# A change to a kernel

A Trainium2 kernel in Tile. Each change is traced through the code before it is run; then its result is given, and at the end why.

## The inputs

From the reference program:

~~~python
D_MODEL = 1024
BATCH = 1
SEQ = 1024
DEPTH = 2
DEC_BATCH = 1
DEC_SEQ = 32
PAST_LEN = 512
CHUNK = 64
Q_BLOCK = 128
N_EVEN = (DEPTH + 1) // 2
N_ODD = DEPTH // 2
RET_H = 4
RET_D = 128
RET_W = RET_H * RET_D
ROPE_BASE = 10000.0
FOX_H = 8
FOX_D = 64
FOX_W = FOX_H * FOX_D
AB_IN = 4 * RET_W + 3 * FOX_W + FOX_H
AB_OUT = RET_W + FOX_W
S5_GROUP = 16
S5_G = D_MODEL // S5_GROUP
S5_P = 64
DT_MIN = 1e-3
DT_MAX = 1e-1
MEM_LEN = 256
X_H = 4
X_D = D_MODEL // X_H
D_FF = 4 * D_MODEL
EPS = 1e-6
NEG_INF = -1e30
F32 = jnp.float32
kernel_name = 'hybrid_retention_fox_s5_stream_step'
~~~

The reference program's inputs, by name, type and shape:

~~~text
x_prompt: float32 [1, 1024, 1024]
x_sample: float32 [1, 32, 1024]
cache_ret_state: float32 [1, 1, 4, 128, 128]
cache_fox_k: float32 [1, 1, 512, 8, 64]
cache_fox_v: float32 [1, 1, 512, 8, 64]
cache_fox_logf: float32 [1, 1, 512, 8]
state_s5_re: float32 [1, 1, 64, 64]
state_s5_im: float32 [1, 1, 64, 64]
cache_mem_k: float32 [2, 1, 256, 4, 256]
cache_mem_v: float32 [2, 1, 256, 4, 256]
mem_prompt: float32 [1, 256, 1024]
norm_w: float32 [2, 6, 1024]
w_in_ab: float32 [1, 1024, 3592]
b_fox_f: float32 [1, 8]
ret_gn_w: float32 [1, 4, 128]
w_out_ab: float32 [1, 1024, 1024]
w_in_c: float32 [1, 1024, 1024]
s5_lambda_re: float32 [1, 64, 64]
s5_lambda_im: float32 [1, 64, 64]
s5_log_dt: float32 [1, 64]
s5_b_re: float32 [1, 64, 64, 16]
s5_b_im: float32 [1, 64, 64, 16]
s5_c_re: float32 [1, 64, 16, 64]
s5_c_im: float32 [1, 64, 16, 64]
s5_d: float32 [1, 64, 16]
w_glu: float32 [1, 1024, 2048]
mem_norm_w: float32 [2, 1024]
w_xq: float32 [2, 1024, 1024]
w_xk: float32 [2, 1024, 1024]
w_xv: float32 [2, 1024, 1024]
w_xo: float32 [2, 1024, 1024]
w_up: float32 [2, 1024, 4096]
w_down: float32 [2, 4096, 1024]
~~~

## The kernel

This version passes the check below. Parts that the changes do not touch are left out, as marked.

~~~python
from contextlib import ExitStack
import numpy as np
import concourse.bass as bass
from concourse import mybir
from concourse.masks import make_identity
F32 = mybir.dt.float32
F32R = mybir.dt.float32r
AF = mybir.ActivationFunctionType
ALU = mybir.AluOpType
AX = mybir.AxisListType
EPS = 1e-6
NG = (384, 384, 288)
# ... lines 13 to 17 left out
def _body(tc, A, stop=None):
    nc = tc.nc
    MULT, ADD, SUB = ALU.mult, ALU.add, ALU.subtract
    mm = nc.tensor.matmul
    act = nc.scalar.activation
    vtt = nc.vector.tensor_tensor
    gtt = nc.gpsimd.tensor_tensor
    stt = nc.vector.scalar_tensor_tensor
    dma = nc.sync.dma_start
    adma = nc.scalar.dma_start
    es = ExitStack()
    with es:
        pool = lambda name, **kw: es.enter_context(tc.tile_pool(name=name, bufs=1, **kw))
        dr = pool("dr", space=bass.MemoryType.DRAM)
        cp, wp, xp, npl = pool("cp"), pool("wp"), pool("xp"), pool("npl")
        psm = pool("psm", space=bass.MemoryType.PSUM)
        def bank(tag="mm", bufs=3):
            return psm.tile([128, 512], F32, tag=tag, bufs=bufs, name=tag)
        def ba():
            return bank("a", 2)
        def bb():
            return bank("b", 2)
        def bc():
            return bank("c", 1)
        ident = cp.tile([128, 128], F32, name="ident")
        make_identity(nc, ident)
        ones_c = cp.tile([128, 1], F32, name="ones_c")
        nc.vector.memset(ones_c, 1.0)
        mhalf = cp.tile([128, 16], F32, name="mhalf")
        nc.vector.memset(mhalf, -0.5)
# ... lines 48 to 53 stand in the diff
            m = src.shape[-1]
            n = nk * m
            st = wp.tile([128, 1040], F32, tag="wst", bufs=2, name="wst")
            dma(st[:, :n], src.rearrange("p k m -> p (k m)"))
            wh = wp.tile([128, 1040], F32R, tag="wh", bufs=4, name="wh")
            wl = wp.tile([128, 1040], F32R, tag="wl", bufs=4, name="wl")
            act(wh[:, :n], st[:, :n], AF.Copy)
            vtt(wl[:, :n], st[:, :n], wh[:, :n].bitcast(F32), op=SUB)
            return wh, wl
# ... lines 63 to 80 stand in the diff
            if gain is None:
                act(h, src, AF.Copy)
                vtt(l, src, h.bitcast(F32), op=SUB)
# ... lines 84 to 132 stand in the diff
                if not last:
                    h, l = xtile(g, "h"), xtile(g, "l")
# ... lines 135 to 141 stand in the diff
                return lambda g, k: A[f"dbg{p}{g}"][:, k, :]
            return lambda g, k: xs_dram[p][g][k][:, :]
        def xin(g, k):
            return A[f"xin{g}"][:, k, :]
# ... lines 146 to 152 stand in the diff
                mt = npl.tile([128, 384], F32, tag="xr", bufs=4, name="mt")[:, :256]
# ... lines 154 to 162 stand in the diff
                mh.append(xtile(0, "mh")[:, :256])
                ml.append(xtile(0, "ml")[:, :256])
                split_to(mh[k], ml[k], mt, gall[:, 12 + l, k : k + 1])
            for b in range(8):
                wh, wl = wload(A["wxk"][l, b], 8)
                ps = bank()[:, :256]
                for k in range(8):
                    s = slice(k * 128, k * 128 + 128)
                    mm3(ps, wh[:, s], wl[:, s], mh[k], ml[k], k == 0, k == 7)
                o = mp.tile([128, 256], F32, tag="mo", bufs=2, name="mo")
                vtt(o, ps, rrm, op=MULT)
                dma(A["mk"][l, b], o)
            for c in range(4):
                w0 = wload(A["wxv"][l, c, 0], 4)
                w1 = wload(A["wxv"][l, c, 1], 4)
                for t in range(2):
                    ps = bank()[:, :256]
                    for k in range(8):
                        wh, wl = (w0, w1)[k // 4]
# ... lines 182 to 195 left out
        def s5_prepare(sp):
            def st_(n, shape):
                return sp.tile(shape, F32, name=n)
# ... lines 199 to 343 left out
        X = [[], [], []]
        rcol, rrow = [], []
        for g in range(3):
            acc = acc_tile(NG[g])
            for k in range(8):
                xr = npl.tile([128, 384], F32, tag="xr", bufs=4, name="xr")
# ... lines 350 to 354 left out
            rc = rstd_cols(acc, 3, 1.0 / 1024)
# ... lines 356 to 359 left out
            rr = npl.tile([128, 384], F32, tag="rrow", bufs=3, name="rrow")
# ... lines 361 to 363 left out
        mix_dram = [[dr.tile([128, NG[g]], F32, name=f"mix{k}{g}") for g in range(3)] for k in range(4)]
        fq_dram = [dr.tile([128, T], F32, name=f"fq{b}") for b in range(4)]
        sum_dram = dr.tile([2, 8, 1024], F32, name="sumd")
        c8_dram = dr.tile([8, 4, 1024], F32R, name="c8d")
        TT = [(t // 3, t % 3, 128) for t in range(8)] + [(2, 2, 32)]
        def tokmajor(w2, ncol, t, ps):
            g, i, w = TT[t]
            cs = slice(i * 128, i * 128 + w)
            for k in range(8):
                wh, wl = w2[k // 4]
                s = slice((k % 4) * ncol, (k % 4) * ncol + ncol)
                h, l = X[g][k]
# ... lines 376 to 382 stand in the diff
            dma(bf, A["bfox"])
            wv = [[wload(A["wfv"][half, kh], 4) for kh in range(2)] for half in range(2)]
            for half in range(2):
                for t in range(9):
                    g, i, w = TT[t]
                    ps = bank()[:w, :260]
                    tokmajor(wv[half], 260, t, ps)
                    vt = m0.tile([128, 256], F32, tag="vt", bufs=3, name="vt")
                    act(vt[:w], ps[:, :256], AF.Copy, scale=rcol[g][:w, i : i + 1])
                    adma(A["fv"][t * 128 : t * 128 + w, half], vt[:w])
                    stt(zf[:w, t, half * 4 : half * 4 + 4], ps[:, 256:260], rcol[g][:w, i : i + 1], bf[:w, half * 4 : half * 4 + 4], op0=MULT, op1=ADD)
            s5_prepare(s5p)
# ... lines 395 to 430 left out
            crow = m0.tile([8, 1024], F32R, name="crow")
            clow = m0.tile([8, 1024], F32R, name="clow")
            for j, sgn in enumerate((8.0, -8.0)):
                act(crow, cc, AF.Copy, scale=sgn)
                stt(clow, cc, sgn, crow.bitcast(F32), op0=MULT, op1=SUB)
                nc.gpsimd.dma_start(c8_dram[:, 2 * j, :], crow)
                nc.gpsimd.dma_start(c8_dram[:, 2 * j + 1, :], clow)
            ccs = m0.tile([8, 544], F32, name="ccs")
            cumsum(ccs, [(lc[:, t, :], 128) for t in range(4)] + [(lf[:32, 8, :], 32)])
            c8s_dram = dr.tile([8, 2, 544], F32, name="c8sd")
            for j, sgn in enumerate((8.0, -8.0)):
                o = m0.tile([8, 544], F32, tag="c8s", bufs=2, name="c8s")
                nc.vector.tensor_scalar(o, ccs, sgn, None, op0=MULT)
# ... lines 444 to 450 stand in the diff
                for t in range(9):
                    g, i, w = TT[t]
                    ps = bank()[:w, :256]
                    tokmajor(w2, 256, t, ps)
                    act(rv[t][:w, hp * 256 : hp * 256 + 256], ps, AF.Copy, scale=rcol[g][:w, i : i + 1])
            cR = [m1.tile([128, 384], F32, name=f"cR{g}") for g in range(3)]
            sR = [m1.tile([128, 384], F32, name=f"sR{g}") for g in range(3)]
            for g in range(3):
                for tt_, nm in ((cR[g], "rcos"), (sR[g], "rsin")):
                    dma(tt_[:, : NG[g]], A[nm][:, OFF[g] : OFF[g] + NG[g]])
                    gtt(tt_[:, : NG[g]], tt_[:, : NG[g]], rrow[g][:, : NG[g]], op=MULT)
            msk = m1.tile([128, 4, 128], F32, name="msk")
# ... lines 463 to 473 left out
            for h in range(4):
# ... lines 475 to 494 left out
                def chunk(t, S, decay, need_state):
# ... lines 496 to 503 left out
                    if S is not None:
                        qs = m1.tile([128, 128], F32, tag="qs", bufs=2, name="qs")[:, :w]
# ... lines 506 to 508 left out
                    if need_state:
                        pk = ba()[:w, :128]
                        nc.tensor.transpose(pk, k_, ident)
                        kw = m1.tile([128, 128], F32, tag="kw", bufs=2, name="kw")[:w]
# ... lines 513 to 525 left out
                    rs = m1.tile([128, 1], F32, tag="brs", bufs=2, name="brs")
                    nc.vector.tensor_scalar(rs[:w], mv_[:w, 1:2], EPS, None, op0=ADD)
                    gtt(rs[:w], rs[:w], mhalf[:w, 0:1], op=ALU.pow)
                    on = m1.tile([128, 128], F32, tag="on", bufs=2, name="on")[:w]
# ... lines 530 to 532 left out
                    mx = m1.tile([128, 128], F32, tag="mx", bufs=3, name="mx")[:, :w]
# ... lines 534 to 540 left out
                S0 = m1.tile([128, 128], F32, tag="S0", bufs=1, name="S0")
                dma(S0, A["ret0"][:, h, :])
                S = chunk(8, S0, float(np.exp(lg[h] * 32)), True)
                dma(A["rets"][:, h, :], S)
        if stop == "ret":
            return
        M = [[None] * 8 for _ in range(3)]
        for g in range(3):
            for k in range(4, 8):
# ... lines 550 to 558 stand in the diff
            for s in range(2):
                d = {n: m2.tile([128, 1024], F32R, name=f"{n}{s}") for n in ("qa", "ka")}
                d["qb"] = m2.tile([70, 1024], F32R, name=f"qb{s}")
                d["kb"] = m2.tile([70, 1024], F32R, name=f"kb{s}")
                nc.vector.memset(d["qb"][64:70].bitcast(F32), 1.0)
                nc.vector.memset(d["kb"][64:70].bitcast(F32), 1.0)
                d["V"] = m2.tile([128, 8, 65], F32, name=f"V{s}")
                nc.gpsimd.memset(d["V"][:, :, 64:65], 1.0)
                sets.append(d)
            def fox_prep(hd):
                d = sets[hd % 2]
                qa, ka, qb, kb = d["qa"], d["ka"], d["qb"], d["kb"]
                z = m2.tile([128, 1024], F32, tag="z", bufs=2, name="z")
# ... lines 572 to 581 left out
                vtt(kb[0:64], zk, ka[64:128].bitcast(F32), op=SUB)
                nc.gpsimd.dma_start(qb[66:68, :], c8_dram[hd, 0:2, :])
                nc.gpsimd.dma_start(kb[64:66, :], c8_dram[hd, 2:4, :])
            def fox_max(hd):
                d = sets[hd % 2]
                qa, ka, qb, kb = d["qa"], d["ka"], d["qb"], d["kb"]
                mx = m2.tile([128, 8, 4], F32, tag="mx", bufs=2, name="mx")
                nc.gpsimd.memset(mx, -3.0e38)
                for i in range(8):
                    qs = slice(i * 128, i * 128 + 128)
                    for c in range(0, i * 128 + 128, 512):
                        e = min(c + 512, i * 128 + 128)
                        ps = ba()
# ... lines 595 to 601 stand in the diff
                                nc.vector.reduce_max(mx[:, i, c // 512 : c // 512 + 1], ps[:, : e - c - 128], axis=AX.X)
                        else:
                            nc.vector.reduce_max(mx[:, i, c // 512 : c // 512 + 1], ps, axis=AX.X)
                m8 = m2.tile([128, 8], F32, tag="m8", bufs=2, name="m8")
                nc.vector.reduce_max(m8, mx, axis=AX.X)
                pm = ba()[:8, :128]
                nc.tensor.transpose(pm, m8, ident)
                mr = m2.tile([40, 128], F32R, tag="mr", bufs=2, name="mr")
                act(mr[0:8], pm, AF.Copy, scale=-1.0)
                stt(mr[32:40], pm, -1.0, mr[0:8].bitcast(F32), op0=MULT, op1=SUB)
                for j in range(2):
                    nc.gpsimd.dma_start(qb[68 + j : 69 + j, :].rearrange("o (i t) -> o i t", i=8), mr[32 * j : 32 * j + 8, :])
            def fox_out(hd):
# ... lines 615 to 638 left out
                ri = m2.tile([64, 1024], F32, tag="ri", bufs=1, name="ri")
                dma(ri, sum_dram[1, hd : hd + 1, :].to_broadcast([64, 1024]))
                om = m2.tile([128, 1024], F32, tag="om", bufs=1, name="om")[r0 : r0 + 64]
                vtt(om, ou[0:64], ri, op=MULT)
                for g in range(3):
                    cs = slice(OFF[g], min(OFF[g] + 384, 1024))
                    h, l = (v[r0 : r0 + 64, : cs.stop - cs.start] for v in M[g][4 + hd // 2])
                    act(h, om[:, cs], AF.Copy)
                    gtt(l, om[:, cs], h.bitcast(F32), op=SUB)
            fox_prep(0)
            fox_max(0)
            for hd in range(8):
                if hd < 7:
# ... lines 652 to 658 stand in the diff
            qs = m3.tile([66, 8, 32], F32, name="qsm")
            nc.vector.memset(qs[64:66], 1.0)
            for b in range(4):
                dma(qs[0:64, 2 * b : 2 * b + 2, :], fq_dram[b][:, 1024:1056].rearrange("(h d) t -> d h t", h=2))
            dma(qs[65:66, :, :], c8s_dram[:, 0, 512:544])
            msk4 = m3.tile([128, 32], F32, name="msk4")
            dma(msk4, A["cmasks"])
            os_ = m3.tile([32, 8, 64], F32, name="os")
            for hb in range(2):
                ks = m3.tile([66, 4, 544], F32, tag="ks", bufs=1, name="ks")
# ... lines 669 to 678 left out
                mx = m3.tile([128, 4], F32, tag="smx", bufs=2, name="smx")
# ... lines 680 to 710 left out
        for g in range(3):
            for k in range(4):
                xr = npl.tile([128, 384], F32, tag="xr", bufs=4, name="xr")
                dma(xr[:, : NG[g]], mix_dram[k][g][:, :])
                h, l = xtile(g, "h"), xtile(g, "l")
                split_to(h, l, xr[:, : NG[g]])
                M[g][k] = (h, l)
        if stop == "fox":
            for g in range(3):
                for k in range(8):
                    h, l = M[g][k]
                    o = npl.tile([128, 384], F32, tag="xr", bufs=4, name="dbg")
                    vtt(o[:, : NG[g]], h.bitcast(F32), l.bitcast(F32), op=ADD)
                    dma(xfin(g, k), o[:, : NG[g]])
# ... lines 725 to 756 stand in the diff
                    mvh = ca.tile([128, 2, 256], F32R, tag="mvh", bufs=1, name="mvh")
                    mvl = ca.tile([128, 2, 256], F32R, tag="mvl", bufs=1, name="mvl")
                    f = ca.tile([128, 2, 256], F32, tag="mf", bufs=1, name="mf")
                    dma(f, A["mk"][l, 2 * hd : 2 * hd + 2].rearrange("b p m -> p b m"))
                    split_to(mkh, mkl, f)
                    f = ca.tile([128, 2, 256], F32, tag="mf", bufs=1, name="mf")
                    dma(f, A["mv"][l, :, hd * 256 : hd * 256 + 256].rearrange("(t p) d -> p t d", p=128))
                    split_to(mvh, mvl, f)
                    sk = ca.tile([128, 2, 256], F32, tag="sk", bufs=1, name="sk")
                    dma(sk, A["cmk"][l, hd])
                    sv = ca.tile([128, 2, 256], F32, tag="sv", bufs=1, name="sv")
                    dma(sv, A["cmv"][l, hd])
# ... lines 769 to 796 stand in the diff
                        ptl = ca.tile([128, 2, 384], F32R, tag="ptl", bufs=2, name="ptl")
                        O[g][2 * hd] = (xtile(g, "oh") if hd > 1 else otile(g), xtile(g, "ol") if hd > 1 else otile(g))
                        O[g][2 * hd + 1] = (xtile(g, "oh") if hd > 1 else otile(g), xtile(g, "ol") if hd > 1 else otile(g))
                        for t in range(nt):
                            cs = slice(t * 128, t * 128 + 128)
                            ps = ba()[:, :256]
                            for k in range(2):
                                qh, ql, _ = Q[g][k]
# ... lines 805 to 811 stand in the diff
                            act(pth[:, :, cs], pt, AF.Copy)
                            vtt(ptl[:, :, cs], pt, pth[:, :, cs].bitcast(F32), op=SUB)
                        if g == 2:
# ... lines 815 to 821 stand in the diff
                                nc.tensor.transpose(pt[:, m], p[:, m * 128 : m * 128 + 128], ident[:32, :32])
                            act(pst, pt, AF.Copy)
                        for dv in range(2):
                            ds_ = slice(dv * 128, dv * 128 + 128)
                            ps = ba()
                            for m in range(2):
                                mm3(ps[:, :n], mvh[:, m, ds_], mvl[:, m, ds_], pth[:, m, :n], ptl[:, m, :n], m == 0, m == 1)
                            oh, ol = O[g][2 * hd + dv]
                            act(oh[:, :n], ps[:, :n], AF.Copy)
                            vtt(ol[:, :n], ps[:, :n], oh[:, :n].bitcast(F32), op=SUB)
                            if g == 2:
                                ps = bc()
                                for m in range(2):
# ... lines 835 to 854 stand in the diff
                    H[g][b] = (h, lo)
                gemm(4, lambda b: wload(A["wup"][l, 4 * c + b], 8), lambda g, k: X[g][k], evac_up, 4)
                ws = [wload(A["wdn"][l, c, s], 4) for s in range(4)]
                for g in range(3):
                    acc = acc_tile(NG[g]) if c == 7 else None
                    for o in range(8):
                        wh, wl = ws[o // 2]
# ... lines 862 to 898 stand in the diff
            dma(x0s, A["s5x0s"])
            so = sp.tile([128, 64, 2], F32, name="so")
            uts = {}
            def evac_u(b, g, ps):
                if g == 0:
# ... lines 904 to 911 stand in the diff
                for j in range(8):
                    dma(U[16 * j : 16 * j + 16], Ud[f][:, j, :].rearrange("(g c) n -> c g n", c=16))
                Gm = sp.tile([128, 8, 128], F32, tag="Gm", bufs=1, name="Gm")
                nc.gpsimd.dma_start(Gm, g_dram[f][:, :, :])
                Hm = sp.tile([128, 8, 128], F32, tag="Hm", bufs=1, name="Hm")
                nc.gpsimd.dma_start(Hm, h_dram[f].rearrange("p g a n -> p (g a) n"))
                Tm = sp.tile([128, 8, 128], F32, tag="Tm", bufs=1, name="Tm")
                nc.gpsimd.dma_start(Tm, t_dram[:, 8 * f : 8 * f + 8, :])
                gs = slice(4 * f, 4 * f + 4)
                ET = sp.tile([128, 2, 4, 132], F32, tag="ET", bufs=2, name="ET")
                nc.gpsimd.dma_start(ET, e_dram[f][:, :, :, :])
                p1 = sp.tile([128, 2, 4, 132], F32, tag="p1", bufs=1, name="p1")
                p2 = sp.tile([128, 2, 4, 132], F32, tag="p2", bufs=1, name="p2")
# ... lines 925 to 953 left out
                for par in range(2):
                    rows = slice(64 * par, 64 * par + 64)
                    vtt(Xp[0:64, :, par, 1:133], VC[rows, 0], p2[rows, 1], op=SUB)
                    vtt(Xp[64:128, :, par, 1:133], VC[rows, 1], p2[rows, 0], op=ADD)
                xg = Xp.rearrange("p g a n -> p (g a) n")
                act(so[:, 8 * f : 8 * f + 8, 0], xg[:, :, 128], AF.Copy)
                act(so[:, 8 * f : 8 * f + 8, 1], xg[:, :, 132], AF.Copy)
                nc.vector.tensor_copy(xg[:, :, 128], x0s[:, 8 * f : 8 * f + 8])
                yt = sp.tile([128, 8, 132], F32, tag="yt", bufs=1, name="yt")
                for gl in range(0, 8, 2):
                    ps = bb()[:, :264].rearrange("p (g n) -> p g n", g=2)
                    for i in range(2):
                        mm(ps[:, i], Tm[:, gl + i, :], U[:, gl + i, :], start=True, stop=False)
                        mm(ps[:, i], Hm[:, gl + i, :], xg[:, gl + i, 0:132], start=False, stop=True)
                    act(yt[:, gl : gl + 2, :], ps, AF.Copy)
# ... lines 969 to 975 stand in the diff
                yf = sp.tile([128, 8, 132], F32, tag="yf", bufs=1, name="yf")
                dma(yf, Yd[f][:, :, :])
                for g in range(3):
                    n = NG[g]
                    src = yf[:, :, 48 * g : 48 * g + n // 8].rearrange("p j c -> p c j")
                    h, l = xtile(g, "h"), xtile(g, "l")
                    hv, lv = (v.rearrange("p (c j) -> p c j", j=8) for v in (h, l))
                    act(hv, src, AF.Copy)
                    vtt(lv, src, hv.bitcast(F32), op=SUB)
                    G[g][f] = (h, l)
        if stop == "s5":
            for g in range(3):
                for k in range(8):
                    h, l = G[g][k]
                    o = npl.tile([128, 384], F32, tag="xr", bufs=4, name="dbg")
# ... lines 991 to 1011 stand in the diff
def _wtok(w, ncol):
    return np.ascontiguousarray(w.reshape(2, 4, 128, -1, ncol).transpose(3, 0, 2, 1, 4))
def _consts():
    f = np.float32
    half = 64
    inv = (10000.0 ** (-np.arange(half) / half)).astype(f)
# ... lines 1018 to 1024 left out
    same = (i[None, :] // 64) == (i[:, None] // 64)
# ... lines 1026 to 1041 left out
def _layin(I):
    I = {k: np.asarray(v) for k, v in I.items()}
    c = np.ascontiguousarray
    D = {}
# ... lines 1046 to 1067 left out
    D["foxv"] = c(I["cache_fox_v"][0, 0].reshape(4, 128, 8, 64).transpose(1, 0, 2, 3))
    D["foxlogf"] = c(I["cache_fox_logf"][0, 0].reshape(4, 128, 8).transpose(1, 0, 2))
    D["cmk"] = c(I["cache_mem_k"][:, 0].reshape(2, 256, 4, 2, 128).transpose(0, 2, 4, 3, 1))
    D["cmv"] = c(I["cache_mem_v"][:, 0].reshape(2, 2, 128, 4, 256).transpose(0, 3, 2, 1, 4))
    def pairs(a):
        return c(np.asarray(a).reshape(32, 2, 64, *a.shape[2:]).transpose(1, 2, 0, *range(3, a.ndim + 1)).reshape(128, 32, *a.shape[2:]))
    D["s5lre"], D["s5lim"] = pairs(I["s5_lambda_re"][0]), pairs(I["s5_lambda_im"][0])
    D["s5ldt"] = pairs(np.broadcast_to(I["s5_log_dt"][0][:, None], (64, 64)))
    D["s5br"], D["s5bi"] = pairs(I["s5_b_re"][0]), pairs(I["s5_b_im"][0])
    D["s5cr"], D["s5ci"] = (pairs(I[n][0].transpose(0, 2, 1)) for n in ("s5_c_re", "s5_c_im"))
    D["s5d"] = c(np.broadcast_to(I["s5_d"][0].reshape(32, 2, 1, 16), (32, 2, 16, 16)).transpose(1, 2, 0, 3).reshape(32, 32, 16))
    D["s5x0p"] = np.stack([pairs(I["state_s5_re"][0, 0]), pairs(I["state_s5_im"][0, 0])], 1)
    D["s5x0s"] = np.concatenate([I["state_s5_re"][0, 0].T, I["state_s5_im"][0, 0].T])
    D["winc"] = _wblk(I["w_in_c"][0])
    wg = _wblk(I["w_glu"][0])
    D["wglu"] = np.stack([wg[:8], wg[8:]], 1).reshape(16, 128, 8, 128)
    D.update(_consts())
    return {k: np.ascontiguousarray(v, dtype=np.float32) for k, v in D.items()}
_OUTS = {
    "y0": (128, 8, 384), "y1": (128, 8, 384), "y2": (128, 8, 288),
    "retp": (128, 4, 128), "rets": (128, 4, 128),
    "fk": (4, 128, T), "fv": (T, 2, 256), "logf": (128, 9, 8),
    "s5st": (128, 64, 2),
    "mk": (2, 8, 128, 256), "mv": (2, 256, 1024),
}
def _layout(R):
    y = np.concatenate([R["y0"], R["y1"], R["y2"]], 2).transpose(1, 0, 2).reshape(1024, T).T
    c = np.ascontiguousarray
    fk = R["fk"].reshape(512, T).T.reshape(T, 8, 64)
    fv = R["fv"].reshape(T, 8, 64)
    lf = R["logf"].transpose(1, 0, 2).reshape(1152, 8)
# ... lines 1099 to 1122 left out
~~~

## The check

Each version is built for the chip and then run in the instruction-level simulator with its race detector on. The run must end, and the outputs must be finite and agree with the reference within bounds. A version can fail by a data race, a semaphore race, a deadlock, NaN or inf, wrong values, a read of memory that it has not written, or a refusal by the build. The simulator fills memory that was never written with NaN and refuses most reads of bytes that still belong to an earlier tile. Tile gives a tile its slot at its first write; tiles of one tag take their slots in the order in which the code first writes them, while other ready work may be reordered; a deadlock over slots is found when the kernel is built.

## Change 1, to the kernel above

~~~diff
--- before.py
+++ after.py
@@ -48,6 +48,8 @@
         gall = cp.tile([128, 14, 8], F32, name="gall")
         dma(gall, A["gall"])
         yp = [None]
+        D1, D2, D3, D4 = 1, 1, 4, 4
+        HP = 300
         def xtile(g, kind):
             return xp.tile([128, NG[g]], F32R, tag="xc" if g == 2 else "xab", bufs=16 if g == 2 else 32, name=f"x{kind}")
         def wload(src, nk):
@@ -63,18 +65,31 @@
         def mm3(ps, lh, ll, rh, rl, start, stop):
             mm(ps, lh, rh, start=start, stop=False)
             mm(ps, lh, rl, start=False, stop=False)
-            mm(ps, ll, rh, start=False, stop=stop)
-        def gemm(nblk, load, rhs, evac, gran, done=None):
+            return mm(ps, ll, rh, start=False, stop=stop)
+        held, NOSYNC = [], mybir.DependencyInfo(mybir.DependencyClass.NoSync, mybir.DependencyReason.DATA)
+        def queue_after(ins, blocks):
+            held.append([ins.ins, blocks])
+        def block_done(last):
+            for h in list(held):
+                h[1] -= 1
+                if h[1] == 0:
+                    tc.add_manual_dep(h[0], last.ins.name, NOSYNC, reason="queue_after")
+                    held.remove(h)
+        def gemm(nblk, load, rhs, evac, gran, done=None, post=None, bank=lambda b: bank()):
             for q in range(0, nblk, gran):
                 ws = [load(b) for b in range(q, min(q + gran, nblk))]
                 for g in range(3):
                     xs = [rhs(g, k) for k in range(8)]
                     for i, (wh, wl) in enumerate(ws):
-                        ps = bank()[:, : NG[g]]
+                        ps = bank(q + i)[:, : NG[g]]
                         for k in range(8):
                             s = slice(k * 128, k * 128 + 128)
-                            mm3(ps, wh[:, s], wl[:, s], xs[k][0], xs[k][1], k == 0, k == 7)
-                        evac(q + i, g, ps)
+                            last = mm3(ps, wh[:, s], wl[:, s], xs[k][0], xs[k][1], k == 0, k == 7)
+                        block_done(last)
+                        with tc.high_priority(offset=HP):
+                            evac(q + i, g, ps)
+                        if post is not None:
+                            post(q + i, g)
                     if done is not None and q + gran >= nblk:
                         done(g)
         def split_to(h, l, src, gain=None):
@@ -84,49 +99,65 @@
             else:
                 act(h, src, AF.Copy, scale=gain)
                 stt(l, src, gain, h.bitcast(F32), op0=MULT, op1=SUB)
-        def rstd_cols(acc, nt, scale, half=False):
-            ps = bc()
+        def rstd_cols(acc, nt, scale, half=False, after=0, r=None, tag="rc", ps=None):
+            ps = bc() if ps is None else ps
             for t in range(nt):
-                mm(ps[:, t : t + 1], acc[:, t * 128 : t * 128 + 128], ones_c, start=True, stop=True)
+                m = mm(ps[:, t : t + 1], acc[:, t * 128 : t * 128 + 128], ones_c, start=True, stop=True)
+                if after:
+                    queue_after(m, after)
             ms = npl.tile([128, 4], F32, tag="ms", bufs=4, name="ms")
-            nc.vector.tensor_scalar(ms[:, :nt], ps[:, :nt], scale, EPS, op0=MULT, op1=ADD)
-            rc = npl.tile([128, 4], F32, tag="rc", bufs=4, name="rc")
+            if r is None:
+                nc.vector.tensor_scalar(ms[:, :nt], ps[:, :nt], scale, EPS, op0=MULT, op1=ADD)
+            else:
+                r2 = npl.tile([128, 4], F32, tag="r2", bufs=3, name="r2")
+                gtt(r2[:, :nt], r[:, :nt], r[:, :nt], op=MULT)
+                stt(ms[:, :nt], ps[:, :nt], scale, r2[:, :nt], op0=MULT, op1=MULT)
+                vtt(ms[:, :nt], ms[:, :nt], r2[:, :nt], op=MULT)
+                nc.vector.tensor_scalar(ms[:, :nt], ms[:, :nt], EPS, None, op0=ADD)
+            rc = npl.tile([128, 4], F32, tag=tag, bufs=4 if tag == "rc" else 6, name=tag)
             gtt(rc[:, :nt], ms[:, :nt], mhalf[:, :nt], op=ALU.pow)
+            if r is not None:
+                gtt(rc[:, :nt], rc[:, :nt], r2[:, :nt], op=MULT)
             if half:
                 nc.vector.tensor_scalar(rc[:, :nt], rc[:, :nt], 0.5, None, op0=MULT)
             return rc
-        def bcast_rows(rc, nt):
+        def bcast_rows(rc, nt, after=0):
             ps = bb()
             for t in range(nt):
-                mm(ps[:, t * 128 : t * 128 + 128], rc[:, t : t + 1].to_broadcast([128, 128]), ident, start=True, stop=True)
+                m = mm(ps[:, t * 128 : t * 128 + 128], rc[:, t : t + 1].to_broadcast([128, 128]), ident, start=True, stop=True)
+                if after:
+                    queue_after(m, after)
             return ps
-        def acc_tile(n):
-            a = npl.tile([128, 384], F32, tag="acc", bufs=3, name="acc")
+        def acc_tile(n, tag="acc"):
+            a = npl.tile([128, 384], F32, tag=tag, bufs=2, name="acc")
             if n < 384:
                 nc.gpsimd.memset(a[:, n:384], 0.0)
             return a
-        def sumsq(acc, src, n, first, tag="tmp", bufs=3):
+        def sumsq(acc, src, n, first, tag="sqb"):
             if first:
                 act(acc[:, :n], src, AF.Square)
             else:
-                sq = npl.tile([128, 384], F32, tag=tag, bufs=bufs, name="sq")
+                sq = npl.tile([128, 384], F32, tag=tag, bufs=2, name="sq")
                 act(sq[:, :n], src, AF.Square)
                 gtt(acc[:, :n], acc[:, :n], sq[:, :n], op=ADD)
-        def prenorm_rows(acc):
-            rc = rstd_cols(acc, 3, 1.0 / 1024)
-            ps = bcast_rows(rc, 3)
+        def prenorm(acc, row):
+            rc = rstd_cols(acc, 3, 1.0 / 1024, after=D3, tag="rc" if row else "rx", ps=ba())
+            if not row:
+                return rc
+            ps = bcast_rows(rc, 3, after=D4)
             rr = npl.tile([128, 384], F32, tag="rrow", bufs=3, name="rrow")
             act(rr, ps[:, :384], AF.Copy)
             return rr
-        def update(g, ys, acc, gpost, xres, xout, last=False, scale=1.0 / 1024, half=False):
+        def update(g, ys, acc, gpost, xres, xout, last=False, row=False, scale=1.0 / 1024, half=False, r=None):
             n = NG[g]
-            ps = bcast_rows(rstd_cols(acc, 3, scale, half), 3)
+            d1, d2 = (0, 0) if last else (D1, D2)
+            ps = bcast_rows(rstd_cols(acc, 3, scale, half, after=d1, r=r), 3, after=d2)
             X = []
-            acc2 = None if last else acc_tile(n)
+            acc2 = None if last else acc_tile(n, "acc2")
             for k in range(8):
                 xr = npl.tile([128, 384], F32, tag="xr", bufs=4, name="xr")
                 dma(xr[:, :n], xres(g, k))
-                t = yp[0].tile([128, 384], F32, tag="upd", bufs=5, name="upd")[:, :n]
+                t = yp[0].tile([128, 384], F32, tag="upd", bufs=4, name="upd")[:, :n]
                 stt(t, ys[k], gall[:, gpost, k : k + 1], ps[:, :n], op0=MULT, op1=MULT)
                 vtt(t, t, xr[:, :n], op=ADD)
                 dma(xout(g, k), t)
@@ -135,7 +166,7 @@
                     split_to(h, l, t, gall[:, gpost + 1, k : k + 1])
                     X.append((h, l))
                     sumsq(acc2, t, n, k == 0)
-            return X, (None if last else prenorm_rows(acc2))
+            return X, (None if last else prenorm(acc2, row))
         xs_dram = [[[dr.tile([128, NG[g]], F32, name=f"xs{p}{g}{k}") for k in range(8)] for g in range(3)] for p in range(5)]
         def xscr(p):
             if f"dbg{p}0" in A:
@@ -146,7 +177,7 @@
         def xfin(g, k):
             return A[f"y{g}"][:, k, :]
         rcm = cp.tile([128, 2], F32, name="rcm")
-        rrm = cp.tile([128, 256], F32, name="rrm")
+        rrm_dram = dr.tile([128, 256], F32, name="rrmd")
         def memory_scale():
             acc = acc_tile(256)
             for k in range(8):
@@ -154,9 +185,13 @@
                 dma(mt, A["memt"][:, k, :])
                 sumsq(acc, mt, 256, k == 0)
             nc.vector.tensor_copy(rcm, rstd_cols(acc, 2, 1.0 / 1024)[:, :2])
+            rrm = npl.tile([128, 384], F32, tag="xr", bufs=4, name="rrm")[:, :256]
             act(rrm, bcast_rows(rcm, 2)[:, :256], AF.Copy)
+            dma(rrm_dram[:, :], rrm)
         def memory(l, mp):
             mh, ml = [], []
+            rrm = mp.tile([128, 256], F32, name="rrm")
+            dma(rrm, rrm_dram[:, :])
             for k in range(8):
                 mt = mp.tile([128, 256], F32, tag="mt", bufs=2, name="mt")
                 dma(mt, A["memt"][:, k, :])
@@ -376,7 +411,7 @@
                 mm(ps, h[:, cs], wh[:, s], start=k == 0, stop=False)
                 mm(ps, l[:, cs], wh[:, s], start=False, stop=False)
                 mm(ps, h[:, cs], wl[:, s], start=False, stop=k == 7)
-        with tc.tile_pool(name="m0", bufs=1) as m0, tc.tile_pool(name="s5p", bufs=1) as s5p:
+        with tc.tile_pool(name="m0", bufs=1, reuse_waits="tile") as m0, tc.tile_pool(name="s5p", bufs=1, reuse_waits="tile") as s5p:
             zf = m0.tile([128, 9, 8], F32, name="zf")
             nc.vector.memset(zf, 0.0)
             bf = m0.tile([128, 8], F32, name="bf")
@@ -444,7 +479,7 @@
                 dma(c8s_dram[:, j, :], o)
         if stop == "fproj":
             return
-        with tc.tile_pool(name="m1", bufs=1) as m1:
+        with tc.tile_pool(name="m1", bufs=1, reuse_waits="tile") as m1:
             rv = [m1.tile([128, 512], F32, name=f"rv{t}") for t in range(9)]
             for hp in range(2):
                 w2 = [wload(A["wrv"][hp, kh], 4) for kh in range(2)]
@@ -550,9 +585,9 @@
                 M[g][k] = (xtile(g, "h"), xtile(g, "l"))
                 for v in M[g][k]:
                     nc.gpsimd.memset(v[:, 0:2].bitcast(F32), 0.0)
-        memp = tc.tile_pool(name="memp", bufs=1)
+        memp = tc.tile_pool(name="memp", bufs=1, reuse_waits="tile")
         mp = memp.__enter__()
-        with tc.tile_pool(name="m2", bufs=1) as m2:
+        with tc.tile_pool(name="m2", bufs=1, reuse_waits="tile") as m2:
             mskq = m2.tile([128, 128], F32, name="mskq")
             dma(mskq, A["cmask"])
             sets = []
@@ -595,7 +630,7 @@
                         mm(ps[:, : e - c], qa[:, qs], ka[:, c:e], start=True, stop=False)
                         mm(ps[:, : e - c], qb[0:68, qs], kb[0:68, c:e], start=False, stop=True)
                         if e == i * 128 + 128:
-                            scr = m2.tile([128, 128], F32, tag="scr", bufs=2, name="scr")
+                            scr = m2.tile([128, 128], F32, tag="scr", bufs=1, name="scr")
                             nc.vector.tensor_tensor_reduce(out=scr, in0=ps[:, e - c - 128 : e - c], in1=mskq, scale=1.0, scalar=-3.0e38,
                                                            op0=ADD, op1=ALU.max, accum_out=mx[:, i, 2:3])
                             if e - c > 128:
@@ -652,7 +687,7 @@
                     fox_prep(hd + 1)
                     fox_max(hd + 1)
                 fox_out(hd)
-        with tc.tile_pool(name="m3", bufs=1) as m3:
+        with tc.tile_pool(name="m3", bufs=1, reuse_waits="tile") as m3:
             Vs = m3.tile([128, 5, 8, 64], F32, name="Vs")
             dma(Vs[:, 0:4], A["foxv"])
             dma(Vs[:32, 4], A["fv"][1024:1056].rearrange("p a (h d) -> p (a h) d", h=4))
@@ -725,32 +760,33 @@
             return
         def ytile(g):
             return yp[0].tile([128, NG[g]], F32, tag="yc" if g == 2 else "yab", bufs=8 if g == 2 else 16, name="y")
-        def proj_out(nblk, load, rhs, evac_y, gpost, xres, xout, gran=4, **kw):
+        def proj_out(nblk, load, rhs, evac_y, gpost, xres, xout, gran=4, gk={}, **kw):
             Y = [[ytile(g) for _ in range(8)] for g in range(3)]
             out, acc = [None] * 3, [None] * 3
             def evac(b, g, ps):
                 if b == nblk - gran:
                     acc[g] = acc_tile(NG[g])
                     for k in range(b * 8 // nblk):
-                        sumsq(acc[g], Y[g][k], NG[g], k == 0, "sqa", 2)
+                        sumsq(acc[g], Y[g][k], NG[g], k == 0, "sqa")
                 k = evac_y(Y, b, g, ps)
                 if b >= nblk - gran and k is not None:
-                    sumsq(acc[g], Y[g][k], NG[g], k == 0, "sqa", 2)
+                    sumsq(acc[g], Y[g][k], NG[g], k == 0, "sqa")
             def done(g):
                 out[g] = update(g, Y[g], acc[g], gpost, xres, xout, **kw)
-            gemm(nblk, load, rhs, evac, gran, done)
+            gemm(nblk, load, rhs, evac, gran, done, **gk)
             return [o[0] for o in out], [o[1] for o in out]
         def evac_copy(Y, b, g, ps):
             act(Y[g][b], ps, AF.Copy)
             return b
-        with tc.tile_pool(name="yp0", bufs=1) as yp[0]:
-            X, rrow = proj_out(8, lambda b: wload(A["wout"][b], 8), lambda g, k: M[g][k], evac_copy, 1, xin, xscr(0))
+        with tc.tile_pool(name="yp0", bufs=1, reuse_waits="tile") as yp[0]:
+            X, rx = proj_out(8, lambda b: wload(A["wout"][b], 8), lambda g, k: M[g][k], evac_copy, 1, xin, xscr(0))
         if stop == "mix0":
             return
-        def cross(l, X, rrow, pin, pout):
+        def cross(l, X, rx):
             gi = l * 6
-            with tc.tile_pool(name=f"ca{l}", bufs=1) as ca:
+            with tc.tile_pool(name=f"ca{l}", bufs=1, reuse_waits="tile") as ca:
                 O = [[None] * 8 for _ in range(3)]
+                rs, nrs = {}, {}
                 for hd in range(4):
                     mkh = ca.tile([128, 2, 256], F32R, tag="mkh", bufs=1, name="mkh")
                     mkl = ca.tile([128, 2, 256], F32R, tag="mkl", bufs=1, name="mkl")
@@ -769,28 +805,28 @@
                     Q = [[None, None] for _ in range(3)]
                     def evac_q(b, g, ps):
                         n = NG[g]
-                        q = npl.tile([128, 384], F32, tag="tmp", bufs=3, name="q")[:, :n]
-                        vtt(q, ps, rrow[g][:, :n], op=MULT)
                         h = ca.tile([128, 384], F32R, tag="qh", bufs=4, name="qh")[:, :n]
                         lo = ca.tile([128, 384], F32R, tag="ql", bufs=4, name="ql")[:, :n]
-                        act(h, q, AF.Copy)
-                        gtt(lo, q, h.bitcast(F32), op=SUB)
+                        act(h, ps, AF.Copy)
+                        vtt(lo, ps, h.bitcast(F32), op=SUB)
                         if g == 2:
-                            qs = ca.tile([128, 32], F32, tag="qsm", bufs=4, name="qsm")
-                            nc.gpsimd.tensor_copy(qs, q[:, 256:288])
+                            qs = ca.tile([128, 32], F32, tag="qsm", bufs=2, name="qsm")
+                            act(qs, ps[:, 256:288], AF.Copy)
                         Q[g][b] = (h, lo, qs if g == 2 else None)
-                        if b == 1:
-                            attend(g)
-                    def softmax(ps, w):
+                    def softmax(ps, w, r, nr):
                         mx = ca.tile([128, 4], F32, tag="mx", bufs=3, name="mx")[:w]
                         nc.vector.reduce_max(mx[:, 0:1], ps, axis=AX.X)
-                        nc.vector.tensor_scalar(mx[:, 1:2], mx[:, 0:1], -1.0 / 16, None, op0=MULT)
+                        vtt(mx[:, 1:2], mx[:, 0:1], nr, op=MULT)
                         p = ca.tile([128, 256], F32, tag="p", bufs=2, name="p")[:w]
-                        act(p, ps, AF.Exp, scale=1.0 / 16, bias=mx[:, 1:2], accum_out=mx[:, 2:3])
+                        act(p, ps, AF.Exp, scale=r, bias=mx[:, 1:2], accum_out=mx[:, 2:3])
                         nc.vector.reciprocal(mx[:, 3:4], mx[:, 2:3])
                         nc.gpsimd.tensor_scalar(p, p, mx[:, 3:4], 1.0, op0=MULT, op1=MULT)
                         return p
                     def attend(g):
+                        if hd == 0:
+                            for d, c in ((rs, 1.0 / 16), (nrs, -1.0 / 16)):
+                                d[g] = ca.tile([128, 4], F32, name=f"rs{g}{c > 0}")
+                                nc.vector.tensor_scalar(d[g][:, :3], rx[g][:, :3], c, None, op0=MULT)
                         nt = 2 if g == 2 else 3
                         n = nt * 128
                         pth = ca.tile([128, 2, 384], F32R, tag="pth", bufs=2, name="pth")
@@ -805,7 +841,7 @@
                                 mm(ps, qh[:, cs], mkh[:, k], start=k == 0, stop=False)
                                 mm(ps, ql[:, cs], mkh[:, k], start=False, stop=False)
                                 mm(ps, qh[:, cs], mkl[:, k], start=False, stop=k == 1)
-                            p = softmax(ps, 128)
+                            p = softmax(ps, 128, rs[g][:, t : t + 1], nrs[g][:, t : t + 1])
                             pt = bb()[:, :256].rearrange("p (m t) -> p m t", m=2)
                             for m in range(2):
                                 nc.tensor.transpose(pt[:, m], p[:, m * 128 : m * 128 + 128], ident)
@@ -815,7 +851,7 @@
                             ps = ba()[:32, :256]
                             for k in range(2):
                                 mm(ps, Q[g][k][2], sk[:, k], start=k == 0, stop=k == 1)
-                            p = softmax(ps, 32)
+                            p = softmax(ps, 32, rs[g][:32, 2:3], nrs[g][:32, 2:3])
                             pt = bb()[:, :64].rearrange("p (m t) -> p m t", m=2)
                             pst = ca.tile([128, 2, 32], F32, tag="pst", bufs=1, name="pst")
                             for m in range(2):
@@ -835,20 +871,20 @@
                                     mm(ps[:, :32], sv[:, m, ds_], pst[:, m], start=m == 0, stop=m == 1)
                                 act(oh[:, 256:288], ps[:, :32], AF.Copy)
                                 vtt(ol[:, 256:288], ps[:, :32], oh[:, 256:288].bitcast(F32), op=SUB)
-                    gemm(2, lambda b: wload(A["wxq"][l, 2 * hd + b], 8), lambda g, k: X[g][k], evac_q, 2)
+                    gemm(2, lambda b: wload(A["wxq"][l, 2 * hd + b], 8), lambda g, k: X[g][k], evac_q, 2, attend)
             return O
         hid = [None]
         def otile(g):
             return hid[0].tile([128, NG[g]], F32R, tag="hc" if g == 2 else "hab", bufs=8 if g == 2 else 16, name="ho")
-        def mlp(l, X, rrow, Y, done):
+        def mlp(l, X, Y, done):
             gi = l * 6
             for c in range(8):
                 H = [[None] * 4 for _ in range(3)]
                 def evac_up(b, g, ps):
                     n = NG[g]
-                    t = npl.tile([128, 384], F32, tag="tmp", bufs=3, name="u")[:, :n]
-                    vtt(t, ps, rrow[g][:, :n], op=MULT)
-                    stt(t, t, 0.0, t, op0=ALU.max, op1=MULT)
+                    t = npl.tile([128, 384], F32, tag="tmp", bufs=2, name="u")[:, :n]
+                    act(t, ps, AF.Relu)
+                    vtt(t, t, t, op=MULT)
                     h, lo = otile(g), otile(g)
                     act(h, t, AF.Copy)
                     gtt(lo, t, h.bitcast(F32), op=SUB)
@@ -862,37 +898,39 @@
                         ps = bank()[:, : NG[g]]
                         for k in range(4):
                             s = slice(k * 256 + (o % 2) * 128, k * 256 + (o % 2) * 128 + 128)
-                            mm3(ps, wh[:, s], wl[:, s], H[g][k][0], H[g][k][1], k == 0, k == 3)
+                            last = mm3(ps, wh[:, s], wl[:, s], H[g][k][0], H[g][k][1], k == 0, k == 3)
+                        if o % 2:
+                            block_done(last)
                         if c == 0:
                             act(Y[g][o], ps, AF.Copy)
                         else:
                             vtt(Y[g][o], Y[g][o], ps, op=ADD)
                         if c == 7:
-                            sumsq(acc, Y[g][o], NG[g], o == 0, "sqa", 2)
+                            sumsq(acc, Y[g][o], NG[g], o == 0, "sqa")
                     if c == 7:
                         done(g, acc)
-        def cross_mlp(l, X, rrow, p, last):
+        def cross_mlp(l, X, rx, p, last):
             gi = l * 6
-            with tc.tile_pool(name=f"hid{l}", bufs=1) as hid[0]:
-                O = cross(l, X, rrow, xscr(p), None)
-                with tc.tile_pool(name=f"yp{l}", bufs=1) as yp[0]:
-                    X, rrow = proj_out(8, lambda b: wload(A["wxo"][l, b], 8), lambda g, k: O[g][k], evac_copy, gi + 3, xscr(p), xscr(p + 1))
+            with tc.tile_pool(name=f"hid{l}", bufs=1, reuse_waits="tile") as hid[0]:
+                O = cross(l, X, rx)
+                with tc.tile_pool(name=f"yp{l}", bufs=1, reuse_waits="tile") as yp[0]:
+                    X, rx = proj_out(8, lambda b: wload(A["wxo"][l, b], 8), lambda g, k: O[g][k], evac_copy, gi + 3, xscr(p), xscr(p + 1))
                     if stop == f"cross{l}":
                         return None
                     Y = [[ytile(g) for _ in range(8)] for g in range(3)]
                     out = [None] * 3
                     def done(g, acc):
-                        out[g] = update(g, Y[g], acc, gi + 5, xscr(p + 1), xfin if last else xscr(p + 2), last=last)
-                    mlp(l, X, rrow, Y, done)
+                        out[g] = update(g, Y[g], acc, gi + 5, xscr(p + 1), xfin if last else xscr(p + 2), last=last, row=True, r=rx[g])
+                    mlp(l, X, Y, done)
             return [o[0] for o in out], [o[1] for o in out]
-        r = cross_mlp(0, X, rrow, 0, False)
+        r = cross_mlp(0, X, rx, 0, False)
         if r is None or stop == "mlp0":
             return
         X, rrow = r
         Yd = [dr.tile([128, 8, 132], F32, name=f"yd{f}") for f in range(8)]
         Ud = [dr.tile([128, 8, 132], F32, name=f"ud{f}") for f in range(8)]
         G = [[None] * 8 for _ in range(3)]
-        with tc.tile_pool(name="s5", bufs=1) as sp:
+        with tc.tile_pool(name="s5", bufs=1, reuse_waits="tile") as sp:
             x0p = sp.tile([128, 2, 32], F32, name="x0p")
             dma(x0p, A["s5x0p"])
             x0s = sp.tile([128, 64], F32, name="x0s")
@@ -904,8 +942,6 @@
                     uts[b] = sp.tile([128, 8, 132], F32, tag="u", bufs=2, name="u")
                 n = NG[g]
                 vtt(uts[b][:, :, 48 * g : 48 * g + n // 8], ps.rearrange("p (c j) -> p j c", j=8), rrow[g][:, :n].rearrange("p (c j) -> p j c", j=8), op=MULT)
-                if g == 2:
-                    s5_block(b, uts.pop(b))
             def s5_block(f, u):
                 adma(Ud[f][:, :, :], u)
                 U = sp.tile([128, 8, 132], F32, tag="U", bufs=2, name="U")
@@ -969,7 +1005,7 @@
                 for j in range(8):
                     adma(Yd[f][:, j, :].rearrange("(g c) n -> c g n", c=16), yt[16 * j : 16 * j + 16])
             X_ = X
-            gemm(8, lambda b: wload(A["winc"][b], 8), lambda g, k: X_[g][k], evac_u, 2)
+            gemm(8, lambda b: wload(A["winc"][b], 8), lambda g, k: X_[g][k], evac_u, 2, post=lambda b, g: s5_block(b, uts.pop(b)) if g == 2 else None)
             dma(A["s5st"], so)
             memory(1, sp)
             for f in range(8):
@@ -991,21 +1027,22 @@
                     vtt(o[:, : NG[g]], h.bitcast(F32), l.bitcast(F32), op=ADD)
                     dma(xfin(g, k), o[:, : NG[g]])
             return
-        with tc.tile_pool(name="glu", bufs=1) as yp[0]:
-            held = {}
+        with tc.tile_pool(name="glu", bufs=1, reuse_waits="tile") as yp[0]:
+            glu_a = {}
             def evac_glu(Y, b, g, ps):
                 n = NG[g]
                 if b % 2 == 0:
-                    held[g] = ps
+                    glu_a[g] = ps
                     return
-                t = npl.tile([128, 384], F32, tag="tmp", bufs=3, name="th")[:, :n]
+                t = yp[0].tile([128, 384], F32, tag="th", bufs=3, name="th")[:, :n]
                 act(t, ps, AF.Tanh, scale=0.5)
-                stt(Y[g][b // 2], t, 1.0, held.pop(g), op0=ADD, op1=MULT)
+                stt(Y[g][b // 2], t, 1.0, glu_a.pop(g), op0=ADD, op1=MULT)
                 return b // 2
-            X, rrow = proj_out(16, lambda b: wload(A["wglu"][b], 8), lambda g, k: G[g][k], evac_glu, 7, xscr(2), xscr(3), scale=0.25 / 1024, half=True)
+            X, rx = proj_out(16, lambda b: wload(A["wglu"][b], 8), lambda g, k: G[g][k], evac_glu, 7, xscr(2), xscr(3), scale=0.25 / 1024, half=True,
+                             gk={"bank": lambda b: ba() if b % 2 else bank()})
         if stop == "mix1":
             return
-        cross_mlp(1, X, rrow, 3, True)
+        cross_mlp(1, X, rx, 3, True)
 def _wblk(w):
     k, m = w.shape
     return np.ascontiguousarray(w.reshape(k // 128, 128, m // 128, 128).transpose(2, 1, 0, 3))
~~~

### Trace

1. Hunks in order.
- Constants `D1..D4 = 1, 1, 4, 4`, `HP`.
- `mm3` returns its last matmul; `held`, `queue_after`, `block_done` add NoSync PE edges; `gemm` gains `post`, `bank`, `high_priority`.
- `rstd_cols`: `after`, `r`, `ps`, tags `r2` (3), `rx` (6). `acc` 3→2, new `acc2` (2), `sqb` (2), `upd` 5→4; `prenorm` takes PSUM tag `a`.
- `rrm` goes through `rrm_dram`.
- `reuse_waits="tile"` on the inner pools; `scr` 2→1.
- `cross`: row scale moves into `softmax` through `rs`/`nrs`; `qsm` 4→2; `attend` becomes `done`.
- `mlp`: Relu then square, `tmp` 3→2, `block_done` on odd `o`; `update` gets `r=rx[g]`.
- `s5_block` moves to `post`; GLU uses tag `th` and bank `a` for odd `b`.

2. Edge direction. `tc.add_manual_dep(h[0], last.ins.name, ...)` either makes the held matmul follow the block's `last`, or the reverse. If the reverse, the edge agrees with trace order and no cycle forms. The name `queue_after` and `block_done` counting later blocks point to the first reading, so that is the one traced: held `m` issues after a later block's final matmul.

3. `proj_out` with `wout`, nblk 8, gran 4. In q=4, `done(0)` runs `update(0)`: its `rstd_cols` (bank `c`) and `bcast_rows` (bank `b`) matmuls wait 1 block, that is g=1, b=4. That block needs a `mm` bank, `ws` and `M[1]`; none comes from `update(0)`. Its evac takes `acc[1]`, the second of 2 slots, while `acc[0]` is still held. `acc[2]` needs `acc[0]`'s slot, freed by the matmul after (g1,b4). No cycle. The prenorm matmuls of g=0 wait 4 blocks: (g1,b4..b7), which do not read `rx[0]`.

4. Crossing into the next gemm. `update(2)`'s two matmul sets wait for `cross` hd0 block (g0,b0), which reads `X[0]` and `wxq` weights. `X[0]` is produced by `update(0)`. The weights need `wh` slots freed after (g2,b4) and (g2,b5). Prenorm of g=2 waits 4 blocks: (g0,b0), (g0,b1), (g1,b0), (g1,b1). `attend(0)` is traced between them and calls `ba()`. Is tag `a` exhausted? Prenorm's `ps=ba()` is written first in code, and tiles of a tag are first written in code order, so `attend(0)`'s `ps = ba()[:, :256]` can only be written after prenorm(2)'s matmul, hence after (g1,b1)'s last matmul. That block needs a `mm` bank: three slots, (g1,b0) third, (g1,b1) reuses (g0,b0)'s bank, freed by `evac_q`, which needs `qh`/`ql` slot 1 of 4. The four evacs fill exactly the four `qh` slots, and the matmul of (g1,b1) needs only the first evac. Then prenorm(2) runs, then `attend(0)`, which frees `qh` for (g2,b0). The chain closes, provided the `ca` pool can be written.

5. Pool entry. `ca0` opens after `yp0` closes and may reuse its bytes. `evac_q` of (g0,b0) writes `qh` in `ca`; if it had to wait for `yp0` tiles of `update(2)`, these depend on matmuls held only until (g0,b0)'s `last`, not its evac, and on `xc` slots. `update(2)`'s `xtile` slots come from `M[2]`, released after (g2,b7). `upd` readers (`sumsq`, `split_to`) do not depend on prenorm(2). No cycle. The meaning of `reuse_waits="tile"` is not printed.

6. `wxo` into `mlp`. Prenorm(2) (row False) waits for up blocks (g0,b0..b3), then frees its `a` bank; `rx[2]` is read only at c=7. `rx` tiles: 3 from `wout`, 3 from `wxo0` fill 6 slots; the GLU's three reuse those released in `cross(0)` (read at hd 0).

7. `mlp` c=7. `update(0)`'s matmuls wait for (g1,o=1); `acc` for g=1 is slot 2, and `Y[1]` adds free the banks. Prenorm(0) with `row=True`: both its `rstd_cols` and `bcast_rows` wait for (g1,o=7); data order rstd then bcast holds. That `bb()` is written before `update(1)`'s `bb()`, held to (g2,o=1): consistent. `acc2` for g=2 needs prenorm(0) done: yes. `update(2)` waits for `winc` (g0,b0), whose evac reads `rrow[0]`, made after (g1,o=7). Prenorm(1) waits (g2,o=7). Prenorm(2) waits `winc` (g0,b0),(g0,b1),(g1,b0),(g1,b1); (g1,b1) needs (g0,b0)'s evac, which writes `u` in `sp`, waiting at worst on `update(2)`, released by (g0,b0). `rrow[2]` is needed at (g2,b0), later. The old `rrow` tiles of the first phase are long released. With `last`, `d1, d2 = (0, 0)` and no prenorm, so nothing is left in `held` at the end.

8. GLU, nblk 16, gran 4, q=12. Even `b` uses `mm`, odd uses `a`. `done(0)`: prenorm's `ps=ba()` is written in code before block (g1,b13)'s `ba()`. Prenorm's matmuls are queued after 4 blocks: (g1,b12), (g1,b13), (g1,b14), (g1,b15). So the tile P of tag `a` is first written after `last` of (g1,b15). The tiles of (g1,b13) and (g1,b15) share tag `a` and are written later in code, so their first writes follow P's. Cycle: P's first write waits for `last` of (g1,b15); (g1,b15)'s first matmul writes an `a` tile that must be first written after P; `last` follows that first matmul in its accumulation. Neither can go first. In step 3 and 7 the four blocks used tag `mm`, which is why no such loop formed; in step 4 `attend`'s `a` tiles lay off the path to the fourth block. Here `gk={"bank": lambda b: ba() if b % 2 else bank()}` puts the block itself on tag `a`. Under the reading of step 2 this is a deadlock found at build.

9. Could the edge point the other way? Then `last` would wait for `m`, which precedes it in trace; the names `queue_after(m, after)` and the exemption `(0, 0) if last` (no later blocks exist after g=2) fit both readings, but the signature `from_inst, to_inst.name` beside "adds a NoSync edge to `ins` from each instruction the block traces" for issue-after means "from" is the waiter. So `h[0]` waits on `last`, and step 8 stands.

10. Values, briefly. MLP: true y = r²·Y; mean y² = r⁴·mean Y²; `ms = ps·scale·r2·r2 + EPS`, `rc·r2` gives the factor on Y. Correct. Softmax: `exp(r/16·s − r/16·max)`, r > 0; the sample tokens are columns 256:288 of g=2, partitions 0:32 of column 2, matching `rs[g][:32, 2:3]`. `acc_tile` zeroes `n:384`, so columns `:3` of `rx[2]`, the ones read, are fully written. `act(h, ps)`, `vtt(lo, ps, h)` have one PSUM input each; `gtt` operands `r`, `r2`, `rc` are SBUF. `rrm_dram` is written by `memory_scale` before `memory` reads it, as `rrm` was; the calls are left out.

11. Forecast. Values and operands hold, and the edges of steps 3 to 7 close. The GLU's last group forms a cycle between the held prenorm write on tag `a` and blocks b13/b15 on the same tag; it rests on the edge direction and first-write order, and would appear at build, before any run.

Verdict before the run: it deadlocks (chance of passing: 35 in 100).

### Result

The version deadlocked.

~~~text
DeadlockException: Deadlock detected!
Tile mm_22728 (needed by I-22729, InstMatmult from kernel.py::66) is waiting for a slot of tag 'mm' (without tag= or offset=, a tile's tag is its name) of pool 'psm' (bufs=3); all of that tag's slots are held by mm_22401, mm_22474, mm_22654.
Tile wh_22940 (needed by I-22942, InstActivation from kernel.py::62) is waiting for a slot of tag 'wh' (without tag= or offset=, a tile's tag is its name) of pool 'wp' (bufs=4); all of that tag's slots are held by wh_22132, wh_22138, wh_22144, wh_22934.
Tile xr_22594 (needed by I-22595, InstDMACopy from kernel.py::159) is waiting for a slot of tag 'xr' (without tag= or offset=, a tile's tag is its name) of pool 'npl' (bufs=4); all of that tag's slots are held by xr_22544, xr_22555, xr_22568, xr_22581.
Tile wst_23405 (needed by I-23406, InstDMACopy from kernel.py::59) is waiting for a slot of tag 'wst' (without tag= or offset=, a tile's tag is its name) of pool 'wp' (bufs=2); all of that tag's slots are held by wst_22938, wst_23399.
If the tiles on a line above must be live at the same time, raise bufs= for their tag or give some of them another tag.
  line 1156, in kernel: with tile.TileContext(nc) as tc:
~~~

## Trying a fix

Step 8 found it. Spacing 73 and 74 makes mm_22401 and mm_22474 the g=1 blocks b12 and b14, mm_22654 the g=2 block b12, mm_22728 its b14; xr_22594 is update(1), k=4. A repair must take prenorm's held write off tag `a`.

~~~diff
--- before.py
+++ after.py
@@ -142,5 +142,5 @@
                 gtt(acc[:, :n], acc[:, :n], sq[:, :n], op=ADD)
         def prenorm(acc, row):
-            rc = rstd_cols(acc, 3, 1.0 / 1024, after=D3, tag="rc" if row else "rx", ps=ba())
+            rc = rstd_cols(acc, 3, 1.0 / 1024, after=D3, tag="rc" if row else "rx")
             if not row:
                 return rc
~~~

Prenorm now writes tag `c`, which no block counted by `D3` uses, so b13 and b15 can take their `a` banks. The new risk is that `c` has one slot. The next `bc()` calls, in the following `update` or in `attend(2)`, come after the fourth counted block in the code, so their order agrees with the edge. Left-out `s5_block` lines also run after it. A second fault behind this one, in pools or values, remains possible. Chance of passing: 83 in 100.

The patched version passed the check.

The pass confirms that moving `prenorm`'s held write off tag `a` opens the cycle, but nothing about a chip, where the patched version was not run. The fault is cured. `prenorm` gives up its two-bank tag and shares the one bank of `c` with `update`. "A repair must take prenorm's held write off tag `a`" is too strong: moving the odd GLU blocks to another tag also breaks this pair.

## Why change 1 failed

The deciding rule is Tile's: tiles of one tag are first written in code order, and a manual edge that holds back the first of them holds back all later ones. Before the change these lines were protected twice. No edge tied a norm's matmul to a later block, and `gemm` took every block's bank from `mm`, while `prenorm`'s column sums used `c`.

On a chip. The build stops while the instructions are being ordered, so no program exists and nothing reaches a chip.

The trace in hindsight. Step 8 decided it. Step 10 says too broadly that the calls are left out, since `memory(1, sp)` is printed in the diff.

Steps 2 and 9 inferred the direction of `add_manual_dep` from names and wording. The deadlock fits only that reading of the cycle, and the patched version, which keeps every edge and changes only the tag of `prenorm`'s bank, supports it. Step 5 left `reuse_waits="tile"` open, and step 10 rested on the left-out calls of `memory_scale` and of `memory` for layer 0. The patch touches neither point, and the patched version passed in the simulator. The trace did not follow the cycle to its visible symptom, the `mm` banks kept by `glu_a`, which the message reports in place of tag `a`.

To carry over. When a manual edge delays a tile's first write until N later blocks finish, list every tile that must be written before the last of those blocks can finish, tiles that only free a slot for it included. Check that none of them that comes later in the code shares the delayed tile's tag, including at call sites that override the bank choice.
